# A change to a kernel

A Trainium2 kernel in Tile. Each change is traced through the code before it is run; then its result is given, and at the end why.

## The inputs

From the reference program:

~~~python
D_MODEL = 1024
BATCH = 1
SEQ = 512
DEPTH = 1
PLE_DIM = 256
RMS_EPS = 1e-6
ROPE_THETA = 10000.0
RET_HEADS = 8
RET_DK = D_MODEL // RET_HEADS
RET_DV = 2 * RET_DK
RET_CHUNK = 128
RET_QK_W = RET_HEADS * RET_DK
RET_V_W = RET_HEADS * RET_DV
NSA_HEADS = 16
NSA_GROUPS = 2
NSA_HPG = NSA_HEADS // NSA_GROUPS
NSA_DH = 64
NSA_Q_W = NSA_HEADS * NSA_DH
NSA_KV_W = NSA_GROUPS * NSA_DH
NSA_GATE_W = 3 * NSA_HEADS
CMP_LEN = 32
CMP_STRIDE = 16
CMP_HIDDEN = 256
SEL_BLOCK = 64
SEL_TOPN = 8
WINDOW = 512
NSA_QBLOCK = 64
FORCE_SCORE = 1e6
NEG_INF = -1e30
MLP_HIDDEN = 4 * D_MODEL
IN_SPLITS = [RET_QK_W, RET_QK_W, RET_V_W, RET_V_W, NSA_Q_W] + [NSA_KV_W] * 6 + [NSA_GATE_W]
D_IN = sum(IN_SPLITS)
kernel_name = "hybrid_retention_nsa_gated_block"
_drawn_inputs = setup_inputs
def setup_inputs(seed: int = 0) -> dict:
    key = jax.random.key(seed)
    ks = jax.random.split(key, 24)
    nrm = lambda k, shape, fan_in: jax.random.normal(k, shape, jnp.float32) * (fan_in ** -0.5)
    gain = lambda k, shape: 1.0 + 0.02 * jax.random.normal(k, shape, jnp.float32)
    L = DEPTH
    offs = jax.random.randint(ks[2], (BATCH, 1), 0, 1024, dtype=jnp.int32)
    return {
        "x": jax.random.normal(ks[0], (BATCH, SEQ, D_MODEL), jnp.float32),
        "p": jax.random.normal(ks[1], (DEPTH, BATCH, SEQ, PLE_DIM), jnp.float32),
        "positions": offs + jnp.arange(SEQ, dtype=jnp.int32)[None, :],
        "norm_mix_g": gain(ks[3], (L, D_MODEL)),
        "w_in": nrm(ks[4], (L, D_MODEL, D_IN), D_MODEL),
        "ret_gn_g": gain(ks[5], (L, RET_V_W)),
        "w_ret_o": nrm(ks[6], (L, RET_V_W, D_MODEL), RET_V_W),
        "cmp_pe_k": 0.1 * jax.random.normal(ks[7], (L, CMP_LEN, NSA_DH), jnp.float32),
        "cmp_k_w1": nrm(ks[8], (L, CMP_LEN * NSA_DH, CMP_HIDDEN), CMP_LEN * NSA_DH),
        "cmp_k_w2": nrm(ks[9], (L, CMP_HIDDEN, NSA_DH), CMP_HIDDEN),
        "cmp_pe_v": 0.1 * jax.random.normal(ks[10], (L, CMP_LEN, NSA_DH), jnp.float32),
        "cmp_v_w1": nrm(ks[11], (L, CMP_LEN * NSA_DH, CMP_HIDDEN), CMP_LEN * NSA_DH),
        "cmp_v_w2": nrm(ks[12], (L, CMP_HIDDEN, NSA_DH), CMP_HIDDEN),
        "w_nsa_o": nrm(ks[13], (L, NSA_Q_W, D_MODEL), NSA_Q_W),
        "w_merge_gate": nrm(ks[14], (L, D_MODEL, 2 * D_MODEL), D_MODEL),
        "w_out": nrm(ks[15], (L, D_MODEL, D_MODEL), D_MODEL),
        "norm_mlp_g": gain(ks[16], (L, D_MODEL)),
        "w_mlp_up": nrm(ks[17], (L, D_MODEL, MLP_HIDDEN), D_MODEL),
        "w_mlp_down": nrm(ks[18], (L, MLP_HIDDEN, D_MODEL), MLP_HIDDEN),
        "norm_ple_g": gain(ks[19], (L, D_MODEL)),
        "w_ple_gate": nrm(ks[20], (L, D_MODEL, D_MODEL), D_MODEL),
        "w_ple_proj": nrm(ks[21], (L, PLE_DIM, D_MODEL), PLE_DIM),
        "norm_final_g": gain(ks[22], (D_MODEL,)),
    }
def setup_inputs(seed=0):
    import zlib
    import numpy as np
    out = dict(_drawn_inputs(seed))
    spreads = {}
    factors = {'norm_mix_g': 4.362,
     'ret_gn_g': 8.0,
     'cmp_pe_k': 22.559,
     'cmp_pe_v': 30.16,
     'norm_mlp_g': 12.611,
     'norm_ple_g': 200.0,
     'norm_final_g': 22.487,
     'w_ple_gate': 21.688,
     'p': 8.0,
     'w_ple_proj': 8.0}
    for name, (base, spread) in spreads.items():
        noise = np.random.default_rng([zlib.crc32(name.encode()), seed]).standard_normal(out[name].shape)
        drawn = base * np.exp(spread * noise) if base else spread * noise
        out[name] = __import__('jax').numpy.asarray(drawn.astype(out[name].dtype))
    for name, factor in factors.items():
        out[name] = (out[name] * factor).astype(out[name].dtype)
    return out
~~~

## The kernel

This version passes the check below. Parts that the changes do not touch are left out, as marked.

~~~python
from contextlib import ExitStack
import numpy as np
import concourse.bass as bass
import concourse.tile as tile
from concourse import mybir
F32 = mybir.dt.float32
F32R = mybir.dt.float32r
I32 = mybir.dt.int32
AF = mybir.ActivationFunctionType
ALU = mybir.AluOpType
AX = mybir.AxisListType
PSUM = bass.MemoryType.PSUM
# ... lines 13 to 42 left out
class Item:
    def __init__(self, cost, pe=None, post=None, parts=(), look=None, apart=False):
        self.cost, self.pe, self.post, self.parts = cost, pe, post, tuple(parts)
        self.apart = apart
        self.look = (4 - len(self.parts) if self.parts else 0) if look is None else look
def weave(a, b):
# ... lines 49 to 51 left out
    while a or b:
        if not b or (a and ca / ta <= cb / tb):
            ca += a[0].cost
            out.append(a.pop(0))
        else:
            cb += b[0].cost
            out.append(b.pop(0))
    return out
class Op:
    def __init__(self, eng, cost, fn, deps=(), prio=0.0, take=(), give=()):
        self.eng, self.cost, self.fn, self.deps, self.prio = eng, cost, fn, [d for d in deps if d], prio
        self.take, self.give = tuple(take), tuple(give)
        self.end = None
def arrange(ops, rings):
# ... lines 66 to 68 left out
    slot, out = {}, []
    ops = list(ops)
    while ops:
        best = None
        for i, op in enumerate(ops):
# ... lines 74 to 81 left out
            for tag in op.take:
# ... lines 83 to 91 left out
        op = ops.pop(i)
        op.end = free[op.eng] = t + op.cost
        for tag in op.take:
# ... lines 95 to 103 left out
def _layer_kernel(ctx, tc, a, out):
# ... lines 105 to 114 left out
    def close(*names):
        for n in names:
            open_pools.pop(n).__exit__(None, None, None)
    const = open_("const", bufs=1)
    wp = open_("wp", bufs=2)
    sm = open_("sm", bufs=2)
# ... lines 121 to 163 left out
    def run(items):
        for it in items:
            order.extend(it.parts)
# ... lines 167 to 170 left out
        for it in items:
# ... lines 172 to 185 left out
            if it.pe and it.cost > 0.25:
                for fn in [deferred.pop(0) for _ in range(len(deferred))]:
# ... lines 188 to 190 left out
    def mm3(ps, sh, sl, mh, ml, first, last):
        pe.matmul(ps, sh, mh, start=first, stop=False)
        pe.matmul(ps, sh, ml, start=False, stop=False)
        pe.matmul(ps, sl, mh, start=False, stop=last)
# ... lines 195 to 237 left out
    def parts(pool_, t, tag, name, late=False, **kw):
# ... lines 239 to 242 left out
        if late:
# ... lines 244 to 275 left out
    items = []
    add = items.append
# ... lines 278 to 418 left out
        add(Item(0, None, lambda k=k: make_h(k + 2) if k + 2 <= KT else None))
# ... lines 420 to 477 left out
    items += [vc[0], table_n[1], vc[1], Item(0, lambda: close("nw", "a0"))]
    items += dense("t", [Piece(a["w_nsa"][0])], hs, post_kc)
    items += dense("d", [Piece(a["w_nsa"][2])], hs, post_key(0))
    items += dense("v", [Piece(a["w_nsa"][3])], hs, post_key(1))
# ... lines 482 to 554 left out
    def rope_ret(h, which):
        def post(ps):
# ... lines 557 to 564 left out
            R[h][which] = parts(rw, t1, "r" + which, "r" + which, late=True)
# ... lines 566 to 605 left out
    def head_core(h):
# ... lines 607 to 609 left out
        def inner(m2):
# ... lines 611 to 617 left out
            def post():
                for i in range(2):
# ... lines 620 to 623 left out
                    r["in"].append(parts(P_["rw"], t[:, :n], f"in{mb}", "in", late=True))
# ... lines 625 to 645 left out
            on = r["on"] = P_["rw"].tile([P, NQ, 256], F32, tag="on", name="on")
# ... lines 647 to 683 left out
    def mixed(dense_items, core_items, at=(2, 3, 5, 8)):
        o, core, n = [], dict(zip(at, core_items)), 0
        for it in dense_items:
            o.append(it)
            if it.cost > 2:
                n += 1
                if n in core:
                    o.append(core.pop(n))
        return o + list(core.values())
    d0 = head_dense(0)
    items.append(Item(0, ret_start))
# ... lines 695 to 697 left out
    for it in d0:
        add(it)
        if it.cost > 2:
            if steps:
                items += steps.pop(0)
# ... lines 703 to 708 left out
    for h in range(1, NH):
# ... lines 710 to 715 left out
        items += its
        if h % 2 == 0:
            items += ret_out(h // 2 - 1)
# ... lines 719 to 742 left out
    items += mixed(sum((q_items(i, "dv"[i % 2]) for i in range(3)), []), head_core(NH - 1), (2, 3, 4, 6))
    add(Item(0, lambda: close("rw")))
    items += weave(q_items(3, "t"), ret_out(3))
# ... lines 746 to 752 left out
    class Unit:
# ... lines 754 to 854 left out
        def out(self, i):
            kb, br = self.blocks[i]
            w = T["vcat"][:, br, self.g, kb, :]
            hi, lo = self.pt.pop(i)
# ... lines 859 to 869 left out
        def ops(self, index, q_ready, before):
# ... lines 871 to 879 left out
            for j in range(4):
                first = j == 0
                s.append(op("pe", cols / 1200 + 0.11 + 0.85 * (first and qt == 3), lambda j=j: self.scores(j), q_ready + s[-1:],
                            take=["s"] + [tag] * first + ["t"] * (first and qt == 3)))
# ... lines 884 to 891 left out
            tc_ = op("pe", 0.44, self.turn_c, [gated, before], take=["t"])
            hc = op("act", 0.48, self.high_c, [tc_], take=["pch"])
            lc = op("dve", 0.6, self.low_c, [hc], give=[("t", tc_)])
            last = op("pe", 0.22, self.out_c, [lc], take=["v"], give=[("pch", hc)])
            first, t = last, tc_
            for i in range(nb):
                t = op("pe", 0.44, lambda i=i: self.turn(i), [scale[i], t], take=["t"], give=[(tag, s[0])] * (i == nb - 1))
                hi = op("act", 0.48, lambda i=i: self.high(i), [t], take=["pth"])
                lo = op("dve", 0.6, lambda i=i: self.low(i), [hi], take=["ptl"], give=[("t", t)])
                last = op("pe", 0.43, lambda i=i: self.out(i), [lo, last], give=[("pth", hi), ("ptl", lo)])
            low = op("act", 0.48, self.take_low, [last], take=["ol"])
            op("dve", 0.67, self.take_sum, [low], give=[("ol", low), ("v", first)])
            return out, s, t
    def fill_ops(p, prio, post):
# ... lines 906 to 910 left out
        raw = op("dma", 3.5, None, take=["raw"])
        his, los = [], []
        for i in range(2):
            his.append(op("act", 0.52, lambda i=i: split_part(p, i, False), [raw], take=["hi"], prio=prio - 2))
            los.append(op(("pool", "dve")[i], (1.23, 0.6)[i], lambda i=i: split_part(p, i, True, (pool, dve)[i]), his[-1:] + los[-1:], take=["lo"], give=[("raw", raw)] * i, prio=prio - 2))
        last = None
        for k, it in enumerate(dense("d", [p], hs, lambda ps: st.update(ps=ps), 8)):
            i = k // 4
            last = op("pe", 0.65, it, [los[i], last], take=["d"] * (k == 0), give=[("hi", his[i]), ("lo", los[i])] * (k % 4 == 3))
            if k == 0:
                first = last
        post(op, lambda: st["ps"], last, first)
        return out
    def gate_ret(n, prio):
        o = lambda: T["o_ret"][:, n, :]
        def post(op, ps, last, first):
            th = op("act", 0.48, lambda: act.activation(ps(), ps(), AF.Tanh, scale=0.5), [last])
# ... lines 928 to 930 left out
    def gate_nsa(n, prio):
# ... lines 932 to 934 left out
        def post(op, ps, last, first):
            op("act", 0.48, lambda: tanh(ps), [last], give=[("d", first)])
# ... lines 937 to 939 left out
    def q_fill(i, prio):
        quad, pr = i // 2, i % 2
        def post(op, ps, last, first):
            rope, hi, lo = q_rope(quad, pr, ps)
            r = op("dve", 2.0, rope, [last], take=["nr"], give=[("d", first)])
            x = op("pool", 1.25, None, [r])
            h = op("act", 1.04, hi, [x], take=["q"] * (pr == 0))
# ... lines 947 to 953 left out
    for quad in (0, 1):
        q_taken[quad] = Op("dma", 0.0, None, take=["q"])
    ops = [q_taken[0], q_taken[1]] + sum(fill, [])
    scored, turned = {}, None
    for i, u in enumerate(units):
        mine, s_, turned = u.ops(i, q_done[u.quad], turned)
        ops += mine
        scored.setdefault(u.quad, []).extend(s_)
    for quad, s_ in scored.items():
# ... lines 963 to 1003 left out
    for q, it in enumerate(gate_items(3) + gate_items(3 + 1)):
        items += [it, Item(0, None, lambda q=q: nsa_parts(q))]
    for n in range(KT):
        items += merge_items(n)
        if n + 3 + 2 < KT:
            items += gate_items(n + 3 + 2)
# ... lines 1010 to 1030 left out
    for n in range(KT):
# ... lines 1032 to 1038 left out
        items += dense(next_bank(), [Piece(a["w_out"][n])], (lambda: ms, KT), post_x)
# ... lines 1040 to 1071 left out
        T["x2t"] = fp.tile([P, NQ, D], F32, name="x2t")
        T["ss2"] = fp.tile([P, NQ, 3], F32, name="ss2")
        open_("hid", bufs=1, side="right")
    def load_pp():
        sp.dma_start(T["ppf"], pp_dram)
        sp.dma_start(T["gf"], a["norm_final_g"].broadcast_to([P, D]))
    add(Item(0, mlp_start))
    items += ups[0] + [token_rstd(("acc1",), "n1")] + ups[1] + [bc, Item(0, None, posts[0]), Item(0, None, posts[1])]
    items += sum(ups[2:], [])
    items += sum((down(0, n) for n in range(KT)), [])
    add(Item(0, load_pp))
    items += sum((up(1, i) for i in range(16)), [])
    items += sum((down(1, n) for n in range(KT)), [])
    def ple_start():
        close("hid")
        open_("fw", bufs=1, side="right")
        for p in w_pg[1]:
            issue(p)
    add(Item(0, ple_start))
    def turn_x(t, f2):
        f = slice(f2 * S, (f2 + 1) * S)
        def go():
            T["xt"] = bank("t")
            for k in range(4):
                pe.transpose(T["xt"][:, k * P : (k + 1) * P], T["x1"][4 * f2 + k][:, t * P : (t + 1) * P], ident)
        return Item(0.44, go, lambda: dve.tensor_tensor(T["x2t"][:, t, f], T["xt"], T["ppf"][:, t, f], op=ALU.add))
    def rhalf():
        T["rh"] = sm.tile([P, NQ], F32, tag="rh", name="rh")
        dve.tensor_scalar_mul(T["rh"], T["n2"], 0.5)
    pw = {}
    def finish(t, c0, c1, ps, col):
        f = slice(c0, c1)
        x = lambda: T["x2t"][:, t, f]
        st = {}
        def gate_():
            st["th"] = P_["ew"].tile([P, S], F32, tag="t1", name="pth")
            act.activation(st["th"][:, : c1 - c0], ps(), AF.Tanh, scale=T["rh"][:, t : t + 1])
        def take():
            th = st["th"][:, : c1 - c0]
            dve.tensor_tensor(th, th, T["ppf"][:, t, f], op=ALU.mult)
            dve.tensor_tensor(x(), x(), th, op=ALU.add)
        def square():
            sq = P_["ew"].tile([P, S], F32, tag="sq", name="sq")
            act.activation(sq[:, : c1 - c0], x(), AF.Square, accum_out=T["ss2"][:, t, col : col + 1])
            pool.tensor_tensor(x(), x(), T["gf"][:, f], op=ALU.mult)
        return gate_, take, square
    def deliver(t, cols):
        st = {}
        def factors():
            ss = T["ss2"][:, t, :]
            v = sm.tile([P, 1], F32, tag="fv", name="fv")
            dve.tensor_scalar(v, ss[:, 0:1], 1.0 / D, EPS, op0=ALU.mult, op1=ALU.add)
            for c in range(1, cols):
                dve.scalar_tensor_tensor(v, ss[:, c : c + 1], 1.0 / D, v, op0=ALU.mult, op1=ALU.add)
            st["r"] = rsqrt(v, 1, "fn", pool if t < NQ - 2 else dve)
        def scaled():
            r = st["r"]
            o = P_["ew"].tile([P, D], F32, tag="o", name="o")
            act.activation(o[:, 0:S], T["x2t"][:, t, 0:S], AF.Copy, scale=r[:, 0:1])
            dve.tensor_scalar_mul(o[:, S:], T["x2t"][:, t, S:], r[:, 0:1])
            for i in range(2):
                sp.dma_start(out[t * P : (t + 1) * P, i * S : (i + 1) * S], o[:, i * S : (i + 1) * S])
        return factors, scaled
    w_pg = [[Piece(a["w_ple_gate"][nh, c], keep="fw" if nh else None, mark=c) for c in range(4)] for nh in range(2)]
    def ple(nh, t, k, ps, c0=0, c1=S):
        kk = k % 2
        w = w_pg[nh][k // 2].cols(kk * S + c0, kk * S + c1)
        mm3(ps[:, : c1 - c0], T["gx"][k][0][:, t * P : (t + 1) * P], T["gx"][k][1][:, t * P : (t + 1) * P], *w, k == 0, k == KT - 1)
    first = []
    for k in range(KT):
        for t in range(NQ):
            def go(k=k, t=t):
                if k == t == 0:
                    for i, x in enumerate(("d", "v", "s", "s")):
                        pw[0, i] = bank(x)
                ple(0, t, k, pw[0, t])
            first.append(Item(0.65, go, None, [(w_pg[0][k // 2], k % 2)] if t == 0 else ()))
            if k > 1 and t % 2:
                first.append(Item(0.0, None, lambda i=2 * (k - 2) + t // 2: split_part(w_pg[1][i // 2], i % 2, True, pool)) if 2 * (k - 2) + t // 2 < 8 else Item(0))
    turns = [turn_x(t, f2) for f2 in range(2) for t in range(NQ)]
# ... lines 1152 to 1158 stand in the diff
        late[:] = [square, *ends[:1]]
        last.append(ends[1:])
    for t in range(NQ):
        finished(finish(t, 0, S, lambda t=t: pw[0, t], 0))
    banks = iter("ttdvs")
    for t in range(NQ):
        for c0, c1 in ([(0, S)] if t < NQ - 1 else [(0, S // 2), (S // 2, S)]):
            for k2 in range(4):
                def go(t=t, c0=c0, c1=c1, k2=k2):
                    if k2 == 0:
                        pw[1, t, c0] = bank(next(banks))
                    for k in (2 * k2, 2 * k2 + 1):
                        ple(1, t, k, pw[1, t, c0], c0, c1)
                add(Item(1.3, go))
                for _ in range(2):
                    if behind:
# ... lines 1175 to 1181 stand in the diff
    k, n = w.shape
    return w.reshape(k // D, KT, P, n // P, P).transpose(0, 3, 2, 1, 4).reshape(k // D, n // P, P, KT * P)
def _wide(w, n, kt):
    k, m = w.shape
    return w.reshape(k // (P * kt), kt, P, m // n, n).transpose(3, 0, 2, 1, 4).reshape(m // n, k // (P * kt), P, kt * n)
def _constants():
    c = np.zeros((P, C_COLS), np.float32)
    i = np.arange(P)
    c[:, C_ID : C_ID + P] = np.eye(P)
    causal = np.where(i[None, :] <= i[:, None], 0.0, NEG).astype(np.float32)
    n = np.arange(32)
    for qt in range(NQ):
        seen = 16 * n[None, :] + 31 <= (qt * P + i)[:, None]
        c[:, C_CADD + 32 * qt : C_CADD + 32 * qt + 32] = np.where(seen, 0.0, NEG)
        if qt == 0:
            c[:, C_C01 : C_C01 + 32] = seen
    def inv(dim):
        e = np.arange(0, dim, 2, dtype=np.float32) / np.float32(dim)
        return (10000.0 ** -(e.astype(np.float64))).astype(np.float32)
    c[:, C_INVR] = inv(128)[i % 64]
    c[:, C_SGNR] = 1.0
    c[:, C_SGNR + 1] = -1.0
    c[:, C_INVN] = inv(64)[(i % 64) // 32 * 16 + i % 16]
    c[:, C_SGNN] = c[:, C_SGNN + 1] = np.where(i % 32 < 16, -1.0, 1.0)
    m = np.arange(P)[:, None]
    j = np.arange(S)[None, :]
    decay = np.stack([np.where(j >= m, (1.0 - 2.0 ** (-5.0 - h)) ** np.maximum(j - m, 0), 0.0) * 128**-0.5 for h in range(NH)])
    return c, np.concatenate([causal, causal], 1), decay.astype(np.float32)
def layout(x, p, positions, norm_mix_g, w_in, ret_gn_g, w_ret_o, cmp_pe_k, cmp_k_w1, cmp_k_w2, cmp_pe_v, cmp_v_w1, cmp_v_w2,
           w_nsa_o, w_merge_gate, w_out, norm_mlp_g, w_mlp_up, w_mlp_down, norm_ple_g, w_ple_gate, w_ple_proj, norm_final_g):
    c, mask, decay = _constants()
    w = w_in[0]
    col = np.cumsum([0, 1024, 1024, 2048, 2048, 1024] + [128] * 6 + [48])
    rq, rk, rv, rg, nq, kc, vc, ksl, vsl, kw, vw, ng = (w[:, s:e] for s, e in zip(col[:-1], col[1:]))
    perm = np.concatenate([np.arange(0, 16), np.arange(32, 48), np.arange(16, 32), np.arange(48, 64)])
    def rot(v):
        return v.reshape(D, -1, 64)[:, :, perm].reshape(D, -1)
    def cols(v):
        return v.reshape(-1, P).T
    def w1(v, pm):
        return v.reshape(16, 2, 64, 256)[:, :, pm, :].reshape(16, P, 256).reshape(4, 4, P, 256).transpose(0, 2, 1, 3).reshape(4, P, 1024)
    def pe_(v, pm):
        return v.reshape(16, 2, 64)[:, :, pm].reshape(16, P).T
    def w2(v):
        return np.concatenate([v, v], 1).reshape(2, P, P).transpose(1, 0, 2)
    ident = np.arange(64)
    rqk = np.stack([_tiles(rq)[0], _tiles(rk)[0]], 1)
    rgt = _tiles(rg)[0].reshape(NH, 2, P, 1024)
    return {
        "consts": c,
        "mask": mask,
        "decay": decay,
        "gains": np.concatenate([cols(norm_mix_g[0]), cols(norm_mlp_g[0]), cols(norm_ple_g[0]), cols(ret_gn_g[0])], 1),
        "positions": positions.reshape(1, S),
        "xT": x[0].T.reshape(KT, P, S).transpose(1, 0, 2),
        "pT": p[0, 0].T.reshape(2, P, S).transpose(1, 0, 2),
        "w_ple_proj": _wide(w_ple_proj[0], S, 2)[:, 0],
        "w_ret_qkg": np.concatenate([rqk, rgt], 1),
        "w_ret_v": _wide(rv, 256, 4),
        "w_ret_o": w_ret_o[0].reshape(4, 4, P, 4, 2, P).transpose(0, 3, 2, 4, 1, 5).reshape(4, 4, P, 1024),
        "w_nsa": _tiles(np.concatenate([rot(kc), vc, rot(ksl), rot(kw), rot(nq)], 1))[0],
        "w_nvg": np.concatenate([vsl, vw, ng], 1).reshape(KT, P, 304).transpose(1, 0, 2),
        "cmp_pe": np.stack([pe_(cmp_pe_k[0], perm), pe_(cmp_pe_v[0], ident)], 1),
        "cmp_w1": np.stack([w1(cmp_k_w1[0], perm), w1(cmp_v_w1[0], ident)]),
        "cmp_w2": np.stack([w2(cmp_k_w2[0][:, perm]), w2(cmp_v_w2[0])], 1),
        "w_nsa_o": _tiles(w_nsa_o[0])[0],
        "w_merge_gate": _tiles(w_merge_gate[0])[0],
        "w_out": _tiles(w_out[0])[0],
        "w_mlp_up": _tiles(w_mlp_up[0])[0],
        "w_mlp_down": _tiles(w_mlp_down[0]).reshape(2, 2, KT, P, 1024).transpose(0, 2, 1, 3, 4),
        "w_ple_gate": _wide(w_ple_gate[0], S, 2),
        "norm_final_g": norm_final_g.reshape(1, D),
    }
def kernel(**inputs):
    import concourse.bacc as bacc
    from concourse.bass_utils import run_bass_kernel_spmd
    nc = bacc.Bacc("TRN2", target_bir_lowering=False, num_devices=1)
    arrays, aps = {}, {}
    for name, v in layout(**{k: np.asarray(v) for k, v in inputs.items()}).items():
        v = np.ascontiguousarray(v)
# ... lines 1262 to 1268 left out
~~~

## The check

Each version is built for the chip and then run in the instruction-level simulator with its race detector on. The run must end, and the outputs must be finite and agree with the reference within bounds. A version can fail by a data race, a semaphore race, a deadlock, NaN or inf, wrong values, a read of memory that it has not written, or a refusal by the build. The simulator fills memory that was never written with NaN and refuses most reads of bytes that still belong to an earlier tile. Tile gives a tile its slot at its first write; tiles of one tag take their slots in the order in which the code first writes them, while other ready work may be reordered; a deadlock over slots is found when the kernel is built. The race detector takes semaphore waits and drains, with what follows from them, as order. Queue order serves between TensorE's matmuls and transposes, except in the row-tile case below; on another engine it does not order a compute instruction's write after an earlier compute instruction's read, whatever the distance. It also counts as data races, when nothing orders them, two engines on one PSUM bank and 32-partition quadrant, reads included; two matmuls from different row tiles of one tiling mode into one bank and quadrant; and two Pool instructions in which different Q7 cores both read or both write the same 16 partitions, the cores being counted from each operand's start partition. A wait on an engine's compute instruction covers its earlier compute instructions. Most reads of SBUF or PSUM bytes last written under another tensor's name are refused, padding included.

## Change 1, to the kernel above

~~~diff
--- before.py
+++ after.py
@@ -1152,7 +1152,7 @@
     items += weave(first[:16], turns[:4])
     items += [token_rstd(("acc2",), "n2"), Item(0, None, rhalf)]
     items += weave(first[16:], turns[4:])
-    behind, late, last = [], [], [(), ()]
+    behind, late, last = [], [], [(), (), ()]
     def finished(steps, ends=()):
         gate_, take, square = steps
         behind.extend([gate_] + late + [take, *last.pop(0)])
@@ -1175,7 +1175,7 @@
                         add(Item(0, None, behind.pop(0)))
             ends = deliver(t, 2 + (t == NQ - 1)) if c1 == S else ()
             finished(finish(t, S + c0, S + c1, lambda t=t, c0=c0, n=c1 - c0: pw[1, t, c0][:, :n], 1 + (c0 > 0)), ends)
-    items += [Item(0, None, f) for f in [*behind, late[0], *last[0], late[1], *last[1]]]
+    items += [Item(0, None, f) for f in [*behind, late[0], *last[0], late[1], *last[2]]]
     run(items)
     close("fw", "fp", "ew", "xp", "psp", "dram", "sm", "wp", "const")
 def _tiles(w):
~~~

### Trace

1. Hunk 1: `last` starts as `[(), (), ()]` instead of `[(), ()]`, so `last.pop(0)` returns entries three calls old rather than two. Touched: the emission places of the `scaled` of t=0, 1 and 2, and so the lifetimes of `st["r"]` (named "fn" in `rsqrt`) and of tag "o" in "ew". Hunk 2: the tail takes `*last[2]` instead of `*last[1]`. No shape, PSUM bank or hand-written semaphore is altered.

2. Calls of `finished`: 1 to 4 are the first halves with `ends=()`; 5, 6, 7 are t=0, 1, 2 with `deliver`; for t=3, call 8 has c1=256 and so `()`, while call 9 has c1=512 and `deliver(3, 3)`. Call n emits gate n, `late` (square n-1 and any factors), take n, then `scaled` of call n-3.
   - Call 6: gate, square5, factors t0, take6.
   - Call 7: gate, square6, factors t1, take7, entry of call 4 = `()`.
   - Call 8: gate, square7, factors t2, take8, scaled t0.
   - Call 9: gate, square8, take9, scaled t1.

3. Is any delivery lost, since the tail skips `last[1]`? After call 9, `last` is [scaled t2], [call 8, `()`], [scaled t3]. The tail is the rest of `behind`, `late[0]` = square9, scaled t2, `late[1]` = factors t3, scaled t3. The skipped entry is empty because `if c1 == S else ()` gave call 8 nothing. Four row blocks reach `out`, each once. `late[1]` exists, as call 9 had two ends.

4. Are `behind` entries lost? After call 4 it holds 2+3+3+3 = 11. Each chunk offers 4 x 2 = 8 pops. t=0 leaves 3, and call 5 adds 3 (6). t=1 drains 6, call 6 adds 4; t=2 drains 4, call 7 adds 4; the first chunk of t=3 drains 4, call 8 adds 5; the second drains 5, call 9 adds 4, which `*behind` empties. Gates keep their places, so the reads of `pw` banks handed out by `iter("ttdvs")` keep their order; five chunks take five names.

5. Does each `scaled` read a factor already written? Factors t0 come in call 6, scaled t0 in call 8; t1 in calls 7 and 9; t2 in call 8 and the tail; t3 directly before its `scaled`. `st["r"]` is set in each. The x2t values are final too: square5 holds the last `pool.tensor_tensor(x(), x(), T["gf"][:, f]...)` for t=0 and is emitted in call 6; square7 is emitted in call 8, ahead of scaled t2; square8 and square9 precede scaled t3.

6. Lifetimes of "fn": formerly scaled t0 sat in call 7, ahead of factors t2. Now call 8 writes factors t2 before scaled t0 in code order, while r0 and r1 are both unread. The body of `rsqrt` is left out; assume its result is in `sm`, which has `bufs=2`. Then r2 needs r0's slot, whose release depends on every reader, including `act.activation(o[:, 0:S], ..., scale=r[:, 0:1])` and `dve.tensor_scalar_mul(o[:, S:], ...)` issued later. Does that close a cycle?

7. Scaled t0 needs r0, x2t rows of t=0 and the first "o" tile. None of these comes from r2. Even if the whole of x2t were one dependency, its earlier writers up to take8 (turns, takes, squares) do not read r2; factors t2 only reads ss2 and writes "fv" and "fn". The blocked first write of r2 on DVE can therefore stand aside while the ready scaled t0 runs, since ready work may be reordered and only first writes of one tag keep code order. r0 then frees, and r2 proceeds with a generated wait on both readers. A stall, not a cycle.

8. The same for later tiles: r3 wants r1's slot, and scaled t1 (call 9) is earlier in code. "fv": v2 wants v0, read by `rsqrt` of t0, long done. "o": o0 to o3 are still written in order, each freed by its two output DMAs, which wait on nothing later.

9. Engine legality: the operations are unchanged and only moved. r is an SBUF [P,1] operand, which the Trainium skill's ScalarE and VectorE pages allow as a per-partition scalar. The stale same-engine scalar that the VectorE page warns of is covered by Tile's waits on r.

10. Weighing: all rows are delivered with the right factors, and no bank order moves. The riskiest access is scaled t0 reading r0 after r2 is requested; it is closed by r0's release depending on all its readers and by scaled t0 having no dependence on r2. Residual risk is the unseen `rsqrt` and a slot deadlock at the build. The forecast is a pass.

Verdict before the run: it passes the check (chance of passing: 77 in 100).

### Result

The version deadlocked.

~~~text
DeadlockException: Deadlock detected!
Tile rs_y_11563 (needed by I-11566, InstTensorScalarPtr from kernel.py::222) is waiting for a slot of tag 'fny' of pool 'sm' (bufs=2); all of that tag's slots are held by rs_y_11463, rs_y_11513.
If the tiles on a line above must be live at the same time, raise bufs= for their tag or give some of them another tag.
  line 1265, in kernel: with tile.TileContext(nc) as tc:
~~~

## Trying a fix

Tile rs_y_11563 needs a third slot of tag 'fny' in pool 'sm' (bufs=2), while rs_y_11463 and rs_y_11513 hold both. These are likely the results of `rsqrt(v, 1, "fn", ...)` for t=2, t=0 and t=1. With the third `()` in `last`, call 8 emits gate, square7, factors t2, take8, scaled t0. The factors of t2 thus precede both readers of t0's result in code, and step 7's hope that those readers would be scheduled past the blocked write failed. A repair must emit scaled t0 before factors t2. Raising `bufs` of "sm" would enlarge its other tags too, so the emission line in `finished` is the narrower place. The tail already puts scaled t2 before factors t3.

~~~diff
--- before.py
+++ after.py
@@ -1156,5 +1156,5 @@
     def finished(steps, ends=()):
         gate_, take, square = steps
-        behind.extend([gate_] + late + [take, *last.pop(0)])
+        behind.extend([gate_, *late[:1], take, *last.pop(0), *late[1:]])
         late[:] = [square, *ends[:1]]
         last.append(ends[1:])
~~~

Call 8 becomes gate, square7, take8, scaled t0, factors t2, so t0's readers precede the write that needs their slot. Factors t3 follow scaled t1 of call 9. Two slots then suffice. Each `scaled` keeps the place that the change gave it, list lengths are unchanged, and factors t2 still precede scaled t2 in the tail. The remaining risk is another slot shortage in the unseen `rsqrt` or "ew"; it looks small. Chance of passing: 90 in 100.

The patched version passed the check.

The pass bears out that putting `*late[1:]` last cures the deadlock, though the patched version was not run on a chip. The three-entry list stays. Given up: factors t0, t1 and t2 now follow their call's take. "Each `scaled` keeps the place that the change gave it" is not true of t0, which moves one entry earlier in call 8. That 'fny' belongs to the left-out `rsqrt` was a guess, marked likely. "A repair must emit scaled t0 before factors t2" is too strict: the message also offers a larger `bufs=` for that tag, or another tag for some of the tiles.

## Why change 1 failed

The rule that decides is the message's own: tiles of one tag that must be live together need as many slots. It applies because a slot is given at the first write and returns only after the tile's last use. In the kernel before the change, the two-entry list protected these lines: scaled t0 stood at the end of call 7, ahead of factors t2 in call 8. Why the scheduler could not take scaled t0 first is not printed.

On a chip. The build stops while the instructions are being ordered, so no program exists and nothing reaches a chip.

The trace in hindsight. Step 7 went wrong. Step 6 had already found the order that matters: "Now call 8 writes factors t2 before scaled t0 in code order, while r0 and r1 are both unread". Step 7 then dismissed it with "The blocked first write of r2 on DVE can therefore stand aside while the ready scaled t0 runs". That assumed, unchecked, that the scheduler would pass the blocked write and reach a reader emitted after it. Showing that scaled t0 has no data dependence on r2 did not establish this, so "A stall, not a cycle" did not follow.

Step 10 repeats the error by naming that very access and calling it closed. The call sequence in step 2 and the drain counts in step 4 recount correctly. Step 8's order for t3, scaled t1 ahead of factors t3, holds and is kept in the patched version, but the failing build stopped before it mattered.

To carry over. When a change delays a use of a pooled tile, or moves the first write of a later tile of its tag forward, count in code order how many tiles of that tag are first written before the oldest one's last use, the oldest included, and compare with `bufs`. Do not rely on reordering to bring a later reader ahead of the write that waits for its slot.
